# A change to a kernel

A Trainium2 kernel in raw Bass for eight cores. Each change is traced through the code before it is run; then its result is given, and at the end why.

## The inputs

From the reference program:

~~~python
D_MODEL = 1024
BATCH = 16
SEQ = 4096
DEPTH = 1
PLE_DIM = 256
CHUNK = 128
A_WIDTH = 1024
A_GROUPS = 8
A_GROUP_DIM = A_WIDTH // A_GROUPS
B_WIDTH = 1024
B_CONV = 31
FFN_DIM = 2816
FFN_CONV = 3
IN_COLS = 2 * A_WIDTH + 2 * B_WIDTH + 2 * D_MODEL
EPS_RMS = 1e-6
EPS_LN = 1e-5
kernel_name = "hybrid_gmlp_conformer_gated_block"
def setup_inputs(seed: int = 0) -> dict:
    key = jax.random.key(seed)
    ks = jax.random.split(key, 32)
    f32 = jnp.float32
    def nrm(k, shape, scale):
        return jax.random.normal(k, shape, f32) * scale
    def gain(k, shape):
        return 1.0 + 0.01 * jax.random.normal(k, shape, f32)
    L = DEPTH
    return {
        "x": jax.random.normal(ks[0], (BATCH, SEQ, D_MODEL), f32),
        "p": jax.random.normal(ks[1], (DEPTH, BATCH, SEQ, PLE_DIM), f32),
        "g_mix": gain(ks[2], (L, D_MODEL)),
        "w_in": nrm(ks[3], (L, D_MODEL, IN_COLS), D_MODEL ** -0.5),
        "ln_v_g": gain(ks[4], (L, A_WIDTH)),
        "ln_v_b": nrm(ks[5], (L, A_WIDTH), 0.01),
        "w_s": nrm(ks[6], (L, A_GROUPS, CHUNK, CHUNK), CHUNK ** -0.5),
        "b_s": 1.0 + 0.1 * jax.random.normal(ks[7], (L, A_GROUPS, CHUNK), f32),
        "w_a_out": nrm(ks[8], (L, A_WIDTH, D_MODEL), A_WIDTH ** -0.5),
        "conv_b_w": nrm(ks[9], (L, B_CONV, B_WIDTH), B_CONV ** -0.5),
        "conv_b_b": nrm(ks[10], (L, B_WIDTH), 0.01),
        "ln_b_g": gain(ks[11], (L, B_WIDTH)),
        "ln_b_b": nrm(ks[12], (L, B_WIDTH), 0.01),
        "w_b_out": nrm(ks[13], (L, B_WIDTH, D_MODEL), B_WIDTH ** -0.5),
        "w_o": nrm(ks[14], (L, D_MODEL, D_MODEL), D_MODEL ** -0.5),
        "g_ffn": gain(ks[15], (L, D_MODEL)),
        "w_up": nrm(ks[16], (L, D_MODEL, 2 * FFN_DIM), D_MODEL ** -0.5),
        "ffn_conv_w": nrm(ks[17], (L, FFN_CONV, 2 * FFN_DIM), FFN_CONV ** -0.5),
        "ffn_conv_b": nrm(ks[18], (L, 2 * FFN_DIM), 0.01),
        "w_down": nrm(ks[19], (L, FFN_DIM, D_MODEL), FFN_DIM ** -0.5),
        "g_pg": gain(ks[20], (L, D_MODEL)),
        "w_pg": nrm(ks[21], (L, D_MODEL, D_MODEL), D_MODEL ** -0.5),
        "w_ple": nrm(ks[22], (L, PLE_DIM, D_MODEL), PLE_DIM ** -0.5),
        "g_ple": gain(ks[23], (L, D_MODEL)),
        "g_final": gain(ks[24], (D_MODEL,)),
    }
~~~

## The kernel

This version passes the check below. Parts that the changes do not touch are left out, as marked.

~~~python
import numpy as np
import concourse.bass as bass
import concourse.mybir as mybir
from concourse.bass_utils import run_bass_kernel_spmd
F32 = mybir.dt.float32
BF16 = mybir.dt.bfloat16
U8 = mybir.dt.uint8
AF = mybir.ActivationFunctionType
ALU = mybir.AluOpType
D = 1024
FF = 2816
NFC = 22
T = 512
EPS_RMS = 1e-6
EPS_LN = 1e-5
SAME_ENGINE_SYNC = True
OPT_TINY = True
OPT_CAST = True
OPT_SQ = False
# ... lines 20 to 32 stand in the diff
        n = int(np.prod(shape))
        self.nbytes = n * esz
        ap = arena[0:parts, off:off + n * esz].bitcast(dt)
        if len(shape) == 2:
            ap = ap.rearrange("p (a b) -> p a b", a=shape[0])
        elif len(shape) == 3:
            ap = ap.rearrange("p (a b c) -> p a b c", a=shape[0], b=shape[1])
# ... lines 40 to 43 left out
    def r(self, i=None, n=1):
        if i is None:
            return (self.off, self.nbytes)
        return (self.off + i * self.slot_bytes, n * self.slot_bytes)
# ... lines 48 to 55 left out
        assert w is v or (type(v) in (int, float, str, bool) and w == v) or repr(w) == repr(v), ("late-bound closure variable changed", fn.__code__.co_firstlineno)
class Prog:
# ... lines 58 to 61 left out
        self.lastw = {}
        self.readers = {}
        self.dcnt = {}
        self.small_base = small_base
        self.pe_names = []
    def cells(self, rng):
        if isinstance(rng, tuple) and isinstance(rng[0], str):
            return [rng]
        off, n = rng
        g = 32 if off >= self.small_base else 256
        return [("sb", g, c) for c in range(off // g, (off + n - 1) // g + 1)]
    def _deps(self, eng, reads, writes):
        need = {}
        def add(ev):
            if ev is None:
                return
            sem, val, src = ev
            if src == eng and (eng == "pe" or not SAME_ENGINE_SYNC):
                return
            if need.get(sem, 0) < val:
# ... lines 82 to 91 left out
        wd = self.waited[eng]
        for sem, val in need.items():
            if wd.get(sem, 0) < val:
                wd[sem] = val
                out.append((sem, val))
# ... lines 97 to 105 left out
    def op(self, eng, fns, reads, writes, fresh=False, tag=None):
        if not isinstance(fns, (list, tuple)):
            fns = [fns]
        if fresh:
            for w in writes:
                for c in self.cells(w):
                    assert c not in self.lastw or self.readers.get(c), ("overwriting unread data", c)
        waits = self._deps(eng, reads, writes)
        self.cnt[eng] += 1
        ev = (eng, self.cnt[eng], eng)
        self.ops[eng].append((waits, [_snap(f) for f in fns], (eng, 1), tag))
        self._commit(ev, reads, writes)
    def dma(self, sem, fn, reads, writes, eng="sp"):
        waits = self._deps(eng, reads, writes)
        self.dcnt[sem] = self.dcnt.get(sem, 0) + 16
        ev = (sem, self.dcnt[sem], "dma")
        self.ops[eng].append((waits, [_snap(fn)], (sem, 16), None))
        self._commit(ev, reads, writes)
        return ev
    def wait_all(self, eng, evs):
        waits = []
        wd = self.waited[eng]
        for sem, val, _ in evs:
            if wd.get(sem, 0) < val:
                wd[sem] = val
                waits.append((sem, val))
        self.ops[eng].append((waits, [], None, None))
def build_nc(n_seq, tps):
# ... lines 134 to 136 left out
    x_d = nc.dram_tensor("x", [ntok, D], F32, kind="ExternalInput").ap()
    p_d = nc.dram_tensor("p", [ntok, 256], F32, kind="ExternalInput").ap()
    w_in_d = nc.dram_tensor("w_in", [D, 6144], F32, kind="ExternalInput").ap()
    w_a_d = nc.dram_tensor("w_a_out", [D, D], F32, kind="ExternalInput").ap()
    w_b_d = nc.dram_tensor("w_b_out", [D, D], F32, kind="ExternalInput").ap()
    w_o_d = nc.dram_tensor("w_o", [D, D], F32, kind="ExternalInput").ap()
    w_up_d = nc.dram_tensor("w_up", [D, 2 * FF], F32, kind="ExternalInput").ap()
    w_dn_d = nc.dram_tensor("w_down", [FF, D], F32, kind="ExternalInput").ap()
# ... lines 145 to 155 stand in the diff
    arena = nc.alloc_sbuf_tensor("arena", [128, total], U8)
    cur = [0]
    def alloc(nbytes):
        o = cur[0]
        cur[0] += (nbytes + 511) // 512 * 512
        return o
    def buf(shape, dt, off=None):
        esz = 4 if dt == F32 else 2
        n = int(np.prod(shape)) * esz
        if off is None:
            off = alloc(n)
        return Buf(arena, off, shape, dt, esz)
    XBS = [buf([4, 1024], F32) for _ in range(2)]
    HT = buf([8, 512], BF16)
    WS = [buf([4096], BF16) for _ in range(NSLOT)]
    a1 = alloc(24576)
    GUT = buf([8, 512], BF16, a1)
# ... lines 173 to 190 stand in the diff
    OUTB = buf([4, 1024], F32, a2)
    HBT = [buf([1024], BF16) for _ in range(2)]
    JUNK = buf([1024], BF16)
    JUNKF = buf([1024], F32)
    PIN = buf([4, 256], F32)
    PBF = buf([4, 256], BF16)
    PT = buf([2, 512], BF16)
    GPLEB = buf([1024], F32)
    GFINB = buf([1024], F32)
    WST = buf([8, 128], BF16)
# ... lines 201 to 207 stand in the diff
    def sbuf_small(shape, dt=F32):
        esz = 4 if dt == F32 else 2
        n = int(np.prod(shape)) * esz
        o = cur[0]
        cur[0] += (n + 31) // 32 * 32
        return Buf(arena, o, shape, dt, esz)
    CV = sbuf_small([NCV])
    MHALF = sbuf_small([8])
    EPSB = sbuf_small([1])
    NSC = {k: [[sbuf_small([1]) for _ in range(3)] for _ in range(4)] for k in ("n1a", "n1b", "n2", "n3", "fin")}
# ... lines 218 to 223 stand in the diff
    SSP = sbuf_small([8])
    SP4 = sbuf_small([4])
    assert cur[0] <= total, (cur[0], total)
    ps = nc.alloc_psum_tensor("ps", [128, 4096], F32)
    def bank(b):
        return ps[:, b * 512:(b + 1) * 512]
    def bank_bf(b):
        return ps[:, b * 512:(b + 1) * 512].bitcast(BF16)
    P = Prog(small_base)
# ... lines 233 to 239 stand in the diff
    def wsrc(w_ap, c0, ncol):
        v = w_ap.rearrange("(kc p) n -> p kc n", p=128)
        return lambda kc0, nkc, _v=v, _c0=c0, _n=ncol: _v[:, kc0:kc0 + nkc, _c0:_c0 + _n]
    blocks = []
    def add_simple(w_ap, c0, gbase=None, nk=8, k0=0):
        src = wsrc(w_ap, c0, 512)
        pieces = []
        kc = 0
        while kc < nk:
            n = min(2, nk - kc)
            pieces.append((kc, n, 0, 512, (lambda a, b, _s=src, _k0=k0: _s(a + _k0, b))))
            kc += n
# ... lines 252 to 257 stand in the diff
    for i in range(2):
        add_simple(w_in_d, 5120 + 512 * i, CV_GMIX)
        add_simple(w_b_d, 512 * i)
    for i in range(2):
        add_simple(w_o_d, 512 * i)
    sple = w_ple_d.rearrange("(kc p) n -> p kc n", p=128)
    blocks.append(dict(nk=2, ncol=1024, gbase=None,
                       pieces=[(kc, 1, 0, 1024, (lambda a, b, _s=sple: _s[:, a:a + b, :])) for kc in range(2)]))
    for i in range(11):
        sg = wsrc(w_up_d, 256 * i, 256)
        sv = wsrc(w_up_d, FF + 256 * i, 256)
        pieces = []
        for kc in range(0, 8, 4):
            pieces.append((kc, 4, 0, 256, sg))
            pieces.append((kc, 4, 256, 256, sv))
        blocks.append(dict(nk=8, ncol=512, pieces=pieces, gbase=CV_GFFN))
    for tsg in range(2):
        for half in range(2):
            for (k0, nk) in ((0, 8), (8, 8), (16, 6)):
                add_simple(w_dn_d, 512 * half, None, nk=nk, k0=k0)
                if tsg == 1:
                    blocks[-1]["scr"] = len(blocks) - 1 - 6
    for i in range(2):
# ... lines 281 to 287 stand in the diff
    def slot_view(s, blk):
        nk, ncol = blk["nk"], blk["ncol"]
        return WS[s].ap[:, 0:nk * ncol].rearrange("p (k n) -> p k n", k=nk)
# ... lines 291 to 297 stand in the diff
        seen = set()
        for (kc0, nkc, col0, ncl, src) in blk["pieces"]:
            if (col0, ncl) in seen:
                continue
            seen.add((col0, ncl))
            sap = src(0, nk) if blk["nk"] != 2 or ncol != 1024 else src(0, 2)
            P.dma("cvb%d" % b, (lambda e, _o=dstv[:, :, col0:col0 + ncl], _i=sap: e.dma_start(out=_o, in_=_i)),
                  reads=[], writes=[], eng="pool")
        P.lastw[("dr", b)] = ("cvb%d" % b, P.dcnt["cvb%d" % b], "dma")
        P.readers[("dr", b)] = []
    def pump_convert(upto):
        while conv_issued[0] < min(upto, NBLK):
            record_convert(conv_issued[0])
            conv_issued[0] += 1
    def record_load(n):
        tile_i, b = divmod(n, NBLK)
        s = n % NSLOT
        blk = blocks[b]
        nel = blk["nk"] * blk["ncol"]
# ... lines 317 to 322 stand in the diff
    def pump():
        while wstate["issued"] < nblk_total and wstate["issued"] <= wstate["released"] + NSLOT:
            record_load(wstate["issued"])
            wstate["issued"] += 1
    wnext = [0]
    def get_block():
        n = wnext[0]
        wnext[0] += 1
        pump()
        assert wstate["issued"] > n, "weight block not loadable (slot not released)"
        blk = blocks[n % NBLK]
        s = n % NSLOT
        return n, slot_view(s, blk), (WS[s].off, blk["nk"] * blk["ncol"] * 2)
    def release(n):
        assert n == wstate["released"] + 1, (n, wstate["released"])
        wstate["released"] = n
        pump()
    def mm_group(bk, pairs, reads, out_ap=None, first=True, last=True, tag=None):
        o = bank(bk) if out_ap is None else out_ap
        fns = []
# ... lines 343 to 362 left out
    def norm_apply(xbuf, ts, kind, tag, scale=True):
# ... lines 364 to 366 left out
        bk = next_bank()
        pv = bank_bf(bk).rearrange("p (c t) -> p c t", c=8)
        fns = [(lambda e, c=c: e.transpose(pv[:, c, :], hb.ap[:, c * 128:(c + 1) * 128], IDENT.ap)) for c in range(8)]
        P.op("pe", fns, reads=[hb.r(), IDENT.r()], writes=[("ps", bk)], fresh=True, tag=tag)
        gb = {"n1a": CV_GMIX, "n1b": CV_GMIX, "n2": CV_GFFN, "n3": CV_GPG}[kind]
        for c in range(8):
            if c < 4 or not OPT_D:
                P.op("act", (lambda e, c=c: e.activation(out=HT.ap[:, c, ts * 128:(ts + 1) * 128], in_=pv[:, c, :], func=AF.Identity,
                                                         scale=cvcol(gb, c))),
                     reads=[("ps", bk), CV.r()], writes=[(HT.off + c * 1024 + ts * 256, 256)])
            else:
# ... lines 378 to 390 stand in the diff
    fin = P.dcnt["cst"]
    for c in list(P.lastw):
        ev = P.lastw[c]
        if ev[0] == "cst":
            P.lastw[c] = ("cst", fin, "dma")
    P.op("pool", (lambda e: e.memset(ONES.ap, 1.0)), reads=[], writes=[ONES.r()])
    P.op("pool", (lambda e: e.memset(ONESB.ap, 1.0)), reads=[], writes=[ONESB.r()])
    P.op("pool", (lambda e: e.memset(MHALF.ap, -0.5)), reads=[], writes=[MHALF.r()])
    P.op("pool", (lambda e: e.memset(EPSB.ap, EPS_LN)), reads=[], writes=[EPSB.r()])
    P.op("pool", (lambda e: e.affine_select(out=IDENT.ap, in_=ONESB.ap, pattern=[[-1, 128]], compare_op=ALU.is_equal,
# ... lines 401 to 403 left out
    P.op("pool", (lambda e: e.affine_select(out=wsm, in_=wst_stage, pattern=[[0, 8], [1, 128]], compare_op=ALU.is_ge,
                                            fill=0.0, base=0, channel_multiplier=-1)),
         reads=[(GV.off, 4096)], writes=[(GV.off + 4096, 4096)])
    P.op("dve", (lambda e: e.tensor_copy(out=WST.ap, in_=wsm)), reads=[(GV.off + 4096, 4096)], writes=[WST.r()])
    wsm2 = arena[:, GV.off + 4096:GV.off + 8192].bitcast(F32)
    for h in range(2):
        P.op("pe", [lambda e, h=h: e.matmul(bank(h), lhsT=ONES.ap, rhs=wsm2[:, h * 512:(h + 1) * 512], start=True, stop=True)],
             reads=[(GV.off + 4096, 4096), ONES.r()], writes=[("ps", h)])
    for g in range(8):
# ... lines 413 to 419 stand in the diff
        P.dma("xl%d" % (ti % 2), (lambda e: e.dma_start(out=xb.ap, in_=x_d[ti * T:(ti + 1) * T, :].rearrange("(ts p) d -> p ts d", p=128))),
              reads=[], writes=[xb.r()])
    def n1kind(ti):
        return "n1a" if ti % 2 == 0 else "n1b"
    def load_p(ti):
        P.dma("pl", (lambda e: e.dma_start(out=PIN.ap, in_=p_d[ti * T:(ti + 1) * T, :].rearrange("(ts p) d -> p ts d", p=128))),
# ... lines 426 to 429 left out
    for ts in range(4):
        norm_stats(XBS[0], ts, n1kind(0))
    for ts in range(4):
        norm_apply(XBS[0], ts, n1kind(0), "n1T")
    for ti in range(ntile):
        tt = ti % tps
# ... lines 436 to 442 stand in the diff
        vb = [get_block(), get_block()]
        def v_ts(ts):
# ... lines 445 to 451 stand in the diff
                                                                             in_=bank(bk), func=AF.Gelu)),
                     reads=[("ps", bk)], writes=[GV.r(ts % 2)])
            bn, mv, lv = BN[ts % 2], MV[ts % 2], LV[ts % 2]
            for half in range(2):
                P.op("dve", (lambda e, gv=gv, half=half, bn=bn: e.bn_stats(out=bn.ap[:, half * 6:(half + 1) * 6],
                                                                          in_=gv[:, half * 512:(half + 1) * 512])),
                     reads=[GV.r(ts % 2)], writes=[bn.r()])
            P.op("dve", (lambda e, bn=bn, mv=mv: e.bn_aggr(out=mv.ap, in_=bn.ap)), reads=[bn.r()], writes=[mv.r()])
            P.op("dve", (lambda e, mv=mv, lv=lv: e.tensor_scalar(out=lv.ap[:, 0:1], in0=mv.ap[:, 1:2], scalar1=EPS_LN,
# ... lines 461 to 464 left out
            P.op("dve", (lambda e, gv=gv, mv=mv, lv=lv, ts=ts: e.tensor_scalar(out=NBF.ap[:, ts, :], in0=gv, scalar1=mv.ap[:, 0:1],
                                                                            scalar2=lv.ap[:, 1:2], op0=ALU.subtract, op1=ALU.mult)),
                 reads=[GV.r(ts % 2), mv.r(), lv.r()], writes=[NBF.r(ts)])
        for ts in range(4):
            v_ts(ts)
        release(vb[0][0])
        release(vb[1][0])
        bk = next_bank()
        pv = bank_bf(bk).rearrange("p (c t) -> p c t", c=2)
        fns = [(lambda e, ts=ts, kc=kc, pv=pv: e.transpose(pv[:, kc, ts * 128:(ts + 1) * 128], PBF.ap[:, ts, kc * 128:(kc + 1) * 128], IDENT.ap))
# ... lines 475 to 553 stand in the diff
                fns.append(lambda e, o=o, g=g, ts=ts: e.matmul(o, lhsT=NBF.ap[:, ts, g * 128:(g + 1) * 128], rhs=WST.ap[:, g, :],
                                                              start=True, stop=True))
            P.op("pe", fns, reads=[NBF.r(), WST.r()], writes=[("ps", bk)], fresh=True, tag="mix")
            q = g % 2
            bv = bank(bk).rearrange("p (a t) -> p a t", a=4)
            tv = SQ.ap[:, q, :].rearrange("p (a t) -> p a t", a=4)
            bb = BSB.ap[:, g:g + 1, :].broadcast_to([128, 4, 128])
            P.op("dve", (lambda e, bv=bv, tv=tv, bb=bb, g=g: e.scalar_tensor_tensor(out=tv, in0=bv, scalar=cvcol(CV_LNVG, g), in1=bb,
                                                                                   op0=ALU.mult, op1=ALU.add)),
                 reads=[("ps", bk), BSB.r(g), CV.r()], writes=[SQ.r(q)])
            P.op("dve", (lambda e, g=g, q=q: e.tensor_tensor(out=UMT.ap[:, g, :], in0=SQ.ap[:, q, :], in1=GUT.ap[:, g, :], op=ALU.mult)),
                 reads=[SQ.r(q), GUT.r(g)], writes=[UMT.r(g)])
        def u_blk(blk_i, with_mix):
            n, wv, wr = get_block()
            for j in range(4):
                bk = next_bank()
                mm_group(bk, [(wv[:, kc, j * 128:(j + 1) * 128], HT.ap[:, kc, :]) for kc in range(8)], reads=[HT.r(), wr], tag="u")
                c = blk_i * 4 + j
                P.op("act", (lambda e, c=c, bk=bk: e.activation(out=GUT.ap[:, c, :], in_=bank(bk), func=AF.Gelu)),
                     reads=[("ps", bk)], writes=[GUT.r(c)])
                if with_mix:
                    mix_g(j)
# ... lines 576 to 593 stand in the diff
                    bg = next_bank()
# ... lines 595 to 603 stand in the diff
                                 first=True, last=False, tag="yout")
                        mm_group(by, [(ww[:, kc, j * 128:(j + 1) * 128], ACT_T.ap[:, kc, :]) for kc in range(6, 8)], reads=[ACT_T.r(6, 2), wrw],
                                 first=False, last=True, tag="yout")
                    else:
# ... lines 608 to 624 stand in the diff
        out_branch(SCT, True)
        wo = [get_block(), get_block()]
        for ts in range(4):
            wbk = {}
            if ts == 0:
                for half in range(2):
                    n, wv, wr = wo[half]
                    wbk[half] = next_bank()
                    mm_group(wbk[half], [(MGT.ap[:, kc, 0:128], wv[:, kc, :]) for kc in range(6)], reads=[MGT.r(0, 6), wr],
                             first=True, last=False, tag="wo")
            for half in range(2):
                n, wv, wr = wo[half]
                if ts == 0:
                    bk = wbk[half]
                    mm_group(bk, [(MGT.ap[:, kc, 0:128], wv[:, kc, :]) for kc in range(6, 8)], reads=[MGT.r(6, 2), wr],
                             first=False, last=True, tag="wo")
# ... lines 641 to 655 left out
        n, wv, wr = get_block()
        for ts in range(4):
# ... lines 658 to 667 left out
        for i in range(11):
            n, wv, wr = get_block()
            for q in range(2):
                j = 2 * i + q
                accs = []
                for which in range(2):
# ... lines 674 to 681 left out
                    P.op("act", (lambda e, acc=acc, bk=bk, w2=w2, jj=jj: e.activation(out=acc, in_=bank(bk), func=AF.Identity,
                                                                                   scale=w2, bias=cvcol(CV_FCB, jj))),
# ... lines 684 to 708 left out
        for ts in range(4):
# ... lines 710 to 714 left out
        P.op("pool", (lambda e: e.tensor_tensor(out=SP4.ap, in0=SP4.ap, in1=MHALF.ap[:, 0:4], op=ALU.pow)),
             reads=[SP4.r(), MHALF.r()], writes=[SP4.r()])
        for ts in range(4):
            P.op("dve", (lambda e, ts=ts: e.scalar_tensor_tensor(out=PEN.ap[:, ts, :], in0=PEN.ap[:, ts, :], scalar=SP4.ap[:, ts:ts + 1],
                                                                in1=GPLEB.ap, op0=ALU.mult, op1=ALU.mult)),
                 reads=[PEN.r(ts), SP4.r(), GPLEB.r()], writes=[PEN.r(ts)])
        if ti + 1 < ntile:
            for ts in range(4):
                norm_stats(XBS[(ti + 1) % 2], ts, n1kind(ti + 1))
# ... lines 724 to 733 stand in the diff
                        mm_group(bks[ts], [(HMT.ap[:, k0 + kc, ts * 128:(ts + 1) * 128], wv[:, kc, :]) for kc in range(nk)],
                                 reads=[HMT.r(k0, nk), wr], first=(k0 == 0), last=(k0 == 16), tag="down")
                        if k0 == 16:
                            xs = XB.ap[:, ts, half * 512:(half + 1) * 512]
                            P.op("dve", (lambda e, xs=xs, bk=bks[ts]: e.tensor_tensor(out=xs, in0=xs, in1=bank(bk), op=ALU.add)),
                                 reads=[("ps", bks[ts]), XB.r(ts)], writes=[XB.r(ts)])
                            if half == 1:
                                norm_stats(XB, ts, "n3")
                    release(n)
# ... lines 743 to 749 left out
        def pg_ts(ts):
            for half in range(2):
                n, wv, wr = wpg[half]
# ... lines 753 to 787 left out
        for ts in range(4):
            norm_stats(XB, ts, "fin")
        for ts in range(4):
# ... lines 791 to 800 left out
    with contextlib.ExitStack() as es:
# ... lines 802 to 804 left out
        def replay(e, key):
            for waits, fns, inc, tag in P.ops[key]:
# ... lines 807 to 818 left out
        def _(e):
            replay(e, "sp")
        @block.tensor
        def _(e):
            replay(e, "pe")
        @block.scalar
        def _(e):
            replay(e, "act")
        @block.vector
        def _(e):
            replay(e, "dve")
        @block.gpsimd
        def _(e):
            replay(e, "pool")
    return nc
def prep_shared(inp):
    f = lambda a: np.ascontiguousarray(np.asarray(a, dtype=np.float32))
# ... lines 836 to 854 stand in the diff
    x = np.asarray(inputs["x"], dtype=np.float32)
    p = np.asarray(inputs["p"], dtype=np.float32)[0]
    bsz, seq, _ = x.shape
    ncores = 8
    n_seq = bsz // ncores
    tps = seq // T
# ... lines 861 to 871 left out
~~~

## The check

Each version is built for the chip and then run in the instruction-level simulator with its race detector on. The run must end, and the outputs must be finite and agree with the reference within bounds. A version can fail by a data race, a semaphore race, a deadlock, NaN or inf, wrong values, a read of memory that it has not written, or a refusal by the build. The simulator fills memory that was never written with NaN and refuses most reads of bytes that still belong to an earlier tile.

## Change 1, to the kernel above

~~~diff
--- before.py
+++ after.py
@@ -20,13 +20,16 @@
 OPT_D = False
 NSLOT = 5
 NSTG = 2
-CV_GMIX, CV_GFFN, CV_GPG, CV_LNBG, CV_LNBB, CV_CBB = 0, 8, 16, 24, 32, 40
-CV_CBW = 48
-CV_FCW = CV_CBW + 8 * 31
+CV_GMIX, CV_GFFN, CV_GPG = 0, 8, 16
+CV_FCW = 24
 CV_FCB = CV_FCW + 3 * 44
 CV_LNVG = CV_FCB + 44
 CV_LNVB = CV_LNVG + 8
 NCV = CV_LNVB + 8
+PH = 4
+NU = 36
+NCONV = 9
+R_PLE, R_FIN, R_LNBG, R_LNBB, R_CBB = range(5)
 class Buf:
     def __init__(self, arena, off, shape, dt, esz, parts=128):
         self.off, self.shape, self.esz = off, tuple(shape), esz
@@ -145,11 +148,12 @@
     w_pg_d = nc.dram_tensor("w_pg", [D, D], F32, kind="ExternalInput").ap()
     w_ple_d = nc.dram_tensor("w_ple", [256, D], F32, kind="ExternalInput").ap()
     cv_d = nc.dram_tensor("cv", [128, NCV], F32, kind="ExternalInput").ap()
-    rows_d = nc.dram_tensor("rows", [4, D], F32, kind="ExternalInput").ap()
+    rows_d = nc.dram_tensor("rows", [5, D], F32, kind="ExternalInput").ap()
     bs_d = nc.dram_tensor("bs", [1, 1024], F32, kind="ExternalInput").ap()
     wst_d = nc.dram_tensor("wst", [128, 8, 128], F32, kind="ExternalInput").ap()
     out_d = nc.dram_tensor("out", [ntok, D], F32, kind="ExternalOutput").ap()
-    NBLK = 44
+    wt_d = nc.dram_tensor("wt", [128, 32 * NU], F32, kind="ExternalInput").ap()
+    NBLK = 44 + NCONV
     scr_d = nc.dram_tensor("wscr", [NBLK, 128, 4096], BF16, kind="Internal").ap()
     total = nc.sbuf_bytes_remaining - 64
     total -= total % 64
@@ -173,18 +177,20 @@
     UMT = buf([8, 512], BF16, a1 + 8192)
     NBF = buf([4, 1024], BF16, a1 + 16384)
     HMT = buf([22, 512], BF16, a1)
-    MGT = buf([8, 512], BF16, a1)
-    GLUT = buf([8, 542], BF16)
+    SCT = buf([8, 512], BF16, a1)
+    MGT = buf([8, 512], BF16, a1 + 8192)
+    SIL = buf([4, 1024], BF16, a1 + 16384)
+    GP = buf([32, 136], BF16)
     a2 = alloc(20480)
-    CB = buf([8, 512], F32, a2)
+    CO = buf([4, 1024], F32, a2)
+    TB = buf([2, 512], F32, a2)
     SQ = buf([2, 512], F32, a2 + 16384)
     PEN = buf([4, 1024], F32, a2)
     SG = buf([2, 512], F32, a2 + 16384)
-    STAT = buf([3, 512], F32)
-    SCT = buf([8, 512], BF16)
     a3 = alloc(16384)
     T1 = buf([8, 512], F32, a3)
     GV = buf([2, 1024], F32, a3)
+    GS = buf([8, 4, 128], BF16, a3 + 8192)
     ACC = buf([4, 512], F32, a3)
     GEL = buf([2, 512], F32, a3 + 8192)
     SGP = buf([2, 512], F32, a3 + 12288)
@@ -201,7 +207,11 @@
     IDENT = buf([128], BF16)
     ONESB = buf([128], BF16)
     ONES = buf([128], F32)
-    DG = [buf([128], BF16) for _ in range(8)]
+    LNBG = buf([1024], F32)
+    LNBB = buf([1024], F32)
+    CBBR = buf([1024], F32)
+    WT = buf([32 * NU], BF16)
+    DELTA = buf([32], BF16)
     BSB = buf([8, 128], F32)
     small_base = cur[0]
     cur[0] = small_base
@@ -218,6 +228,9 @@
     BN = [sbuf_small([12]) for _ in range(2)]
     MV = [sbuf_small([2]) for _ in range(2)]
     LV = [sbuf_small([2]) for _ in range(2)]
+    BNB = [sbuf_small([12]) for _ in range(4)]
+    MVB = [sbuf_small([2]) for _ in range(4)]
+    LVB = [sbuf_small([2]) for _ in range(4)]
     HAL = sbuf_small([2, 44])
     HC = sbuf_small([2, 44])
     TMPH = sbuf_small([44])
@@ -233,7 +246,7 @@
     bank_rr = [0]
     def next_bank():
         b = bank_rr[0]
-        bank_rr[0] = (b + 1) % 6
+        bank_rr[0] = (b + 1) % 8
         return b
     def cvcol(base, j):
         return CV.ap[:, base + j:base + j + 1]
@@ -252,6 +265,8 @@
         blocks.append(dict(nk=nk, ncol=512, pieces=pieces, gbase=gbase))
     for c0 in (1024, 1536, 2048, 3072, 2560, 3584, 0, 512):
         add_simple(w_in_d, c0, CV_GMIX)
+    for i in range(NCONV):
+        blocks.append(dict(nk=32, ncol=128, gbase=None, pieces=[], conv=i))
     for i in range(2):
         add_simple(w_in_d, 4096 + 512 * i, CV_GMIX)
         add_simple(w_a_d, 512 * i)
@@ -281,7 +296,7 @@
         add_simple(w_pg_d, 512 * i, CV_GPG)
     assert len(blocks) == NBLK
     sem_names = ["pe", "act", "dve", "pool", "cst", "xl0", "xl1", "pl", "os"] + \
-        ["wl%d" % i for i in range(NSLOT)] + ["cvb%d" % i for i in range(NBLK)]
+        ["wl%d" % i for i in range(NSLOT)] + ["cvb%d" % i for i in range(NBLK)] + ["gp0", "gp1", "wt"]
     sems = {}
     nblk_total = NBLK * ntile
     wstate = dict(issued=0, released=-1, stg=0, ceng=0)
@@ -291,7 +306,7 @@
     conv_issued = [0]
     def record_convert(b):
         blk = blocks[b]
-        if blk.get("scr", b) != b:
+        if blk.get("scr", b) != b or "conv" in blk:
             return
         nk, ncol = blk["nk"], blk["ncol"]
         dstv = scr_d[b, :, 0:nk * ncol].rearrange("p (k n) -> p k n", k=nk)
@@ -317,6 +332,16 @@
         srange = (WS[s].off, nel * 2)
         if tile_i == 0:
             pump_convert(b + 9)
+        if "conv" in blk and tile_i == 0:
+            r0 = blk["conv"] * 128
+            P.op("dve", (lambda e, _o=WS[s].ap.rearrange("p (u c) -> p u c", c=32),
+                         _i=WT.ap[:, r0:r0 + 128].rearrange("p (u c) -> p u c", c=1).broadcast_to([128, 128, 32]),
+                         _d=DELTA.ap.rearrange("p (u c) -> p u c", u=1).broadcast_to([128, 128, 32]):
+                         e.tensor_tensor(out=_o, in0=_i, in1=_d, op=ALU.mult)),
+                 reads=[WT.r(), DELTA.r()], writes=[srange])
+            P.dma("cvb%d" % b, (lambda e, _o=scr_d[b, :, :], _i=WS[s].ap: e.dma_start(out=_o, in_=_i)),
+                  reads=[srange], writes=[("dr", b)])
+            return
         sb = blk.get("scr", b)
         P.dma("wl%d" % s, (lambda e, _o=WS[s].ap[:, 0:nel], _i=scr_d[sb, :, 0:nel]: e.dma_start(out=_o, in_=_i)),
               reads=[("dr", sb)], writes=[srange])
@@ -378,13 +403,14 @@
                 P.op("dve", (lambda e, c=c: e.tensor_scalar(out=HT.ap[:, c, ts * 128:(ts + 1) * 128], in0=pv[:, c, :],
                                                             scalar1=cvcol(gb, c), scalar2=None, op0=ALU.mult)),
                      reads=[("ps", bk), CV.r()], writes=[(HT.off + c * 1024 + ts * 256, 256)])
+    P.dma("wt", (lambda e: e.dma_start(out=WT.ap, in_=wt_d[:, :])), reads=[], writes=[WT.r()], eng="pool")
     pump_convert(9)
     cst_evs = []
     def cdma(out_ap, in_ap, wr):
         cst_evs.append(P.dma("cst", (lambda e, _o=out_ap, _i=in_ap: e.dma_start(out=_o, in_=_i)), reads=[], writes=[wr]))
     cdma(CV.ap, cv_d[:, :], CV.r())
-    cdma(GPLEB.ap, rows_d[2:3, :].partition_broadcast(128), GPLEB.r())
-    cdma(GFINB.ap, rows_d[3:4, :].partition_broadcast(128), GFINB.r())
+    for row, dst in ((R_PLE, GPLEB), (R_FIN, GFINB), (R_LNBG, LNBG), (R_LNBB, LNBB), (R_CBB, CBBR)):
+        cdma(dst.ap, rows_d[row:row + 1, :].partition_broadcast(128), dst.r())
     cdma(arena[:, BSB.off:BSB.off + 4096].bitcast(F32), bs_d[0:1, :].partition_broadcast(128), BSB.r())
     wst_stage = arena[:, GV.off:GV.off + 4096].bitcast(F32).rearrange("p (g t) -> p g t", g=8)
     cdma(wst_stage, wst_d[:, :, :], (GV.off, 4096))
@@ -413,7 +439,11 @@
         P.op("dve", (lambda e, g=g: e.scalar_tensor_tensor(out=BSB.ap[:, g, :], in0=bank(g // 4)[:, (g % 4) * 128:(g % 4 + 1) * 128],
                                                           scalar=cvcol(CV_LNVB, g), in1=BSB.ap[:, g, :], op0=ALU.mult, op1=ALU.add)),
              reads=[("ps", g // 4), BSB.r(g), CV.r()], writes=[BSB.r(g)])
-    onesrow = arena[0:1, ONES.off:ONES.off + 512].bitcast(F32)
+    P.op("dve", (lambda e: e.tensor_tensor(out=DELTA.ap, in0=IDENT.ap[:, 0:32], in1=IDENT.ap[:, 32:64], op=ALU.add)),
+         reads=[IDENT.r()], writes=[DELTA.r()])
+    for i in range(2, 4):
+        P.op("dve", (lambda e, i=i: e.tensor_tensor(out=DELTA.ap, in0=DELTA.ap, in1=IDENT.ap[:, 32 * i:32 * i + 32], op=ALU.add)),
+             reads=[DELTA.r(), IDENT.r()], writes=[DELTA.r()])
     out_evs = []
     def load_x(ti):
         xb = XBS[ti % 2]
@@ -436,7 +466,7 @@
         r0 = ti * T
         XB = XBS[ti % 2]
         if tt == 0:
-            P.op("pool", (lambda e: e.memset(GLUT.ap[:, :, 0:30], 0.0)), reads=[], writes=[GLUT.r()])
+            P.op("pool", (lambda e: e.memset(GP.ap[:, :, 0:8], 0.0)), reads=[], writes=[("gph",)])
             P.op("pool", (lambda e: e.memset(HC.ap, 0.0)), reads=[], writes=[HC.r()])
         if ti + 1 < ntile:
             load_x(ti + 1)
@@ -445,7 +475,7 @@
             gv = GV.ap[:, ts % 2, :]
             for half in range(2):
                 n, wv, wr = vb[half]
-                bk = (6 + half) if ts == 0 else next_bank()
+                bk = next_bank()
                 mm_group(bk, [(HT.ap[:, kc, ts * 128:(ts + 1) * 128], wv[:, kc, :]) for kc in range(8)],
                          reads=ht_ts(ts) + [wr], tag="v")
                 P.op("act", (lambda e, gv=gv, half=half, bk=bk: e.activation(out=gv[:, half * 512:(half + 1) * 512],
@@ -475,79 +505,40 @@
                for ts in range(4) for kc in range(2)]
         P.op("pe", fns, reads=[PBF.r(), IDENT.r()], writes=[("ps", bk)], fresh=True, tag="pT")
         P.op("act", (lambda e, pv=pv: e.copy(out=PT.ap, in_=pv)), reads=[("ps", bk)], writes=[PT.r()])
-        def build_diag(idx):
-            dg = DG[idx % 8]
-            P.op("dve", (lambda e: e.tensor_scalar(out=dg.ap, in0=IDENT.ap, scalar1=cvcol(CV_CBW, idx), scalar2=None, op0=ALU.mult)),
-                 reads=[IDENT.r(), CV.r()], writes=[dg.r()])
+        def spread(h):
+            gsem = "gp%d" % h
+            c0 = 4 * h
+            for i in range(PH):
+                for q in range(4):
+                    dst = GP.ap[32 * i:32 * i + 32, :, :].rearrange("p (c q) n -> p c q n", q=4)[:, c0:c0 + 4, q, 8:136]
+                    src = GS.ap[32 * q:32 * q + 32, c0:c0 + 4, i, :]
+                    P.dma(gsem, (lambda e, dst=dst, src=src: e.dma_start(out=dst, in_=src)),
+                          reads=[GS.r(c0, 4)], writes=[("gp", i, h, q)])
+            for i in range(PH):
+                for q in range(4):
+                    P.lastw[("gp", i, h, q)] = (gsem, P.dcnt[gsem], "dma")
+        def gp_keys(h):
+            return [("gp", i, h, q) for i in range(PH) for q in range(4)]
         for blk_i in range(2):
-            if blk_i == 1:
-                for idx in range(8):
-                    build_diag(idx)
             na, wa, wra = get_block()
             ng, wg, wrg = get_block()
             for j in range(4):
                 c = blk_i * 4 + j
-                bka = 6 if c == 0 else next_bank()
+                bka = next_bank()
                 mm_group(bka, [(wa[:, kc, j * 128:(j + 1) * 128], HT.ap[:, kc, :]) for kc in range(8)], reads=[HT.r(), wra], tag="a")
-                bkg = 7 if c == 0 else next_bank()
+                bkg = next_bank()
                 mm_group(bkg, [(wg[:, kc, j * 128:(j + 1) * 128], HT.ap[:, kc, :]) for kc in range(8)], reads=[HT.r(), wrg], tag="gl")
                 q = c % 2
                 P.op("act", (lambda e, q=q, bkg=bkg: e.activation(out=SQ.ap[:, q, :], in_=bank(bkg), func=AF.Sigmoid)),
                      reads=[("ps", bkg)], writes=[SQ.r(q)])
-                P.op("dve", (lambda e, q=q, c=c, bka=bka: e.tensor_tensor(out=GLUT.ap[:, c, 30:542], in0=bank(bka), in1=SQ.ap[:, q, :],
-                                                                         op=ALU.mult)),
-                     reads=[("ps", bka), SQ.r(q)], writes=[GLUT.r(c)])
+                P.op("dve", (lambda e, q=q, c=c, bka=bka: e.tensor_tensor(out=GS.ap[:, c, :, :], in0=bank(bka).rearrange("p (n i) -> p i n", i=PH),
+                                                                         in1=SQ.ap[:, q, :].rearrange("p (n i) -> p i n", i=PH), op=ALU.mult)),
+                     reads=[("ps", bka), SQ.r(q)], writes=[GS.r(c)])
             release(na)
             release(ng)
-        def lnc_pre(c):
-            P.op("dve", (lambda e, c=c: e.tensor_tensor(out=CB.ap[:, c, :], in0=CB.ap[:, c, :], in1=RSTD, op=ALU.mult)),
-                 reads=[CB.r(c), STAT.r(2)], writes=[CB.r(c)])
-            P.op(("pool" if c % 2 == 0 else "dve"), (lambda e, c=c: e.tensor_tensor(out=CB.ap[:, c, :], in0=CB.ap[:, c, :], in1=MEAN, op=ALU.add)),
-                 reads=[CB.r(c), STAT.r(0)], writes=[CB.r(c)])
-        def lnc_silu(c):
-            P.op("act", (lambda e, c=c: e.activation(out=SCT.ap[:, c, :], in_=CB.ap[:, c, :], func=AF.Silu,
-                                                     scale=cvcol(CV_LNBG, c), bias=cvcol(CV_LNBB, c))),
-                 reads=[CB.r(c), CV.r()], writes=[SCT.r(c)])
-        pend_stats = None
-        def stats_mm(c, first, last):
-            P.op("pe", [lambda e, c=c, first=first, last=last: e.matmul(bank(6), lhsT=ONES.ap, rhs=CB.ap[:, c, :], start=first, stop=last)],
-                 reads=[CB.r(c), ONES.r()], writes=[("ps", 6)], tag="stats")
-            P.op("pe", [lambda e, c=c, first=first, last=last: e.matmul(bank(7), lhsT=ONES.ap, rhs=SQ.ap[:, c % 2, :], start=first, stop=last)],
-                 reads=[SQ.r(c % 2), ONES.r()], writes=[("ps", 7)])
-        for c in range(8):
+            spread(blk_i)
+        def mix_g(g):
             bk = next_bank()
-            for k in range(31):
-                dg = DG[(c * 31 + k) % 8]
-                if c * 31 + k >= 8:
-                    build_diag(c * 31 + k)
-                P.op("pe", [lambda e, dg=dg, c=c, k=k, bk=bk: e.matmul(bank(bk), lhsT=dg.ap, rhs=GLUT.ap[:, c, k:k + 512],
-                                                                     start=(k == 0), stop=(k == 30))],
-                     reads=[dg.r(), GLUT.r(c)], writes=[("ps", bk)], tag=("conv" if k == 0 else None))
-            if pend_stats is not None:
-                stats_mm(pend_stats, pend_stats == 0, False)
-            P.op("act", (lambda e, c=c, bk=bk: e.activation(out=CB.ap[:, c, :], in_=bank(bk), func=AF.Identity, bias=cvcol(CV_CBB, c))),
-                 reads=[("ps", bk), CV.r()], writes=[CB.r(c)])
-            P.op("act", (lambda e, c=c: e.activation(out=SQ.ap[:, c % 2, :], in_=CB.ap[:, c, :], func=AF.Square)),
-                 reads=[CB.r(c)], writes=[SQ.r(c % 2)])
-            pend_stats = c
-        stats_mm(7, False, True)
-        P.op("pool", (lambda e: e.tensor_copy(out=GLUT.ap[:, :, 0:30], in_=GLUT.ap[:, :, 512:542])), reads=[GLUT.r()], writes=[GLUT.r()])
-        MEAN, VAR, RSTD = STAT.ap[:, 0, :], STAT.ap[:, 1, :], STAT.ap[:, 2, :]
-        P.op("dve", (lambda e: e.tensor_scalar(out=MEAN, in0=bank(6), scalar1=1.0 / D, scalar2=None, op0=ALU.mult)),
-             reads=[("ps", 6)], writes=[STAT.r(0)])
-        if OPT_SQ:
-            P.op("act", (lambda e: e.activation(out=VAR, in_=bank(6), func=AF.Square, scale=1.0 / D)), reads=[("ps", 6)], writes=[STAT.r(1)])
-        else:
-            P.op("dve", (lambda e: e.tensor_tensor(out=VAR, in0=MEAN, in1=MEAN, op=ALU.mult)), reads=[STAT.r(0)], writes=[STAT.r(1)])
-        P.op("dve", (lambda e: e.scalar_tensor_tensor(out=VAR, in0=bank(7), scalar=1.0 / D, in1=VAR, op0=ALU.mult, op1=ALU.subtract)),
-             reads=[("ps", 7), STAT.r(1)], writes=[STAT.r(1)])
-        P.op("act", (lambda e: e.activation(out=VAR, in_=VAR, func=AF.Sqrt, bias=EPSB.ap, scale=1.0)),
-             reads=[STAT.r(1), EPSB.r()], writes=[STAT.r(1)])
-        P.op("dve", (lambda e: e.reciprocal(out=RSTD, in_=VAR)), reads=[STAT.r(1)], writes=[STAT.r(2)])
-        P.op("dve", (lambda e: e.scalar_tensor_tensor(out=MEAN, in0=MEAN, scalar=-1.0, in1=RSTD, op0=ALU.mult, op1=ALU.mult)),
-             reads=[STAT.r(0), STAT.r(2)], writes=[STAT.r(0)])
-        def mix_g(g):
-            bk = (6 + g) if g < 2 else next_bank()
             fns = []
             for ts in range(4):
                 o = bank(bk)[:, ts * 128:(ts + 1) * 128]
@@ -576,18 +567,81 @@
                     if j >= 1:
                         mix_g(4 + j - 1)
             return n
-        for c in range(4):
-            lnc_pre(c)
         release(u_blk(0, False))
         release(u_blk(1, True))
         mix_g(7)
-        for c in range(4, 8):
-            lnc_pre(c)
+        cblk = {}
+        def conv_block(b):
+            if b not in cblk:
+                cblk[b] = get_block()
+            return cblk[b]
+        for c in range(8):
+            bk = next_bank()
+            bv = bank(bk).rearrange("p (j c) -> p j c", j=PH)
+            for q in range(4):
+                g = 4 * c + q
+                fns = []
+                rd = {}
+                for k in range(9):
+                    b, mi = divmod(g * 9 + k, 32)
+                    n, wv, wr = conv_block(b)
+                    rd[b] = (wr[0] + mi * 256, 256) if b not in rd else (rd[b][0], rd[b][1] + 256)
+                    w_k = wv[:, mi, :].rearrange("p (j c) -> p j c", j=PH)
+                    fns.append(lambda e, o=bv[:, :, 32 * q:32 * q + 32], l=GP.ap[:, g, 8 - k:136 - k], r=w_k, k=k:
+                               e.matmul(o, lhsT=l, rhs=r, start=(k == 0), stop=(k == 8)))
+                P.op("pe", fns, reads=gp_keys(c // 4) + [("gph",)] + list(rd.values()), writes=[("ps", bk)], fresh=(q == 0), tag="conv")
+                for b in sorted(cblk):
+                    if (b + 1) * 32 <= (g + 1) * 9 and cblk[b][0] > wstate["released"]:
+                        release(cblk[b][0])
+            bb = CBBR.ap[:, c * 128:(c + 1) * 128].rearrange("p (j c) -> p j c", j=1).broadcast_to([128, PH, 128])
+            P.op("dve", (lambda e, c=c, bv=bv, bb=bb: e.tensor_tensor(out=CO.ap[:, :, c * 128:(c + 1) * 128], in0=bv, in1=bb, op=ALU.add)),
+                 reads=[("ps", bk), CBBR.r()], writes=[(CO.off + j * 4096 + c * 512, 512) for j in range(PH)])
+            if c % 4 == 3:
+                h = c // 4
+                for j in range(PH):
+                    P.op("dve", (lambda e, j=j, h=h: e.bn_stats(out=BNB[j].ap[:, h * 6:(h + 1) * 6], in_=CO.ap[:, j, h * 512:(h + 1) * 512])),
+                         reads=[(CO.off + j * 4096 + h * 2048, 2048)], writes=[BNB[j].r()])
+        P.op("pool", (lambda e: e.tensor_copy(out=GP.ap[:, :, 0:8], in_=GP.ap[:, :, 128:136])),
+             reads=gp_keys(0) + gp_keys(1), writes=[("gph",)])
+        def ln_j(j):
+            bn, mv, lv = BNB[j], MVB[j], LVB[j]
+            P.op("dve", (lambda e, bn=bn, mv=mv: e.bn_aggr(out=mv.ap, in_=bn.ap)), reads=[bn.r()], writes=[mv.r()])
+            P.op("dve", (lambda e, mv=mv, lv=lv: e.tensor_scalar(out=lv.ap[:, 0:1], in0=mv.ap[:, 1:2], scalar1=EPS_LN,
+                                                              scalar2=None, op0=ALU.add)),
+                 reads=[mv.r()], writes=[lv.r()])
+            P.op("pool", (lambda e, lv=lv: e.tensor_tensor(out=lv.ap[:, 1:2], in0=lv.ap[:, 0:1], in1=MHALF.ap[:, 0:1], op=ALU.pow)),
+                 reads=[lv.r(), MHALF.r()], writes=[lv.r()])
+        def ln_apply(j):
+            mv, lv = MVB[j], LVB[j]
+            P.op("dve", (lambda e, mv=mv, j=j: e.scalar_tensor_tensor(out=CO.ap[:, j, :], in0=CO.ap[:, j, :], scalar=mv.ap[:, 0:1], in1=LNBG.ap,
+                                                                     op0=ALU.subtract, op1=ALU.mult)),
+                 reads=[CO.r(j), mv.r(), LNBG.r()], writes=[CO.r(j)])
+            P.op("dve", (lambda e, lv=lv, j=j: e.scalar_tensor_tensor(out=CO.ap[:, j, :], in0=CO.ap[:, j, :], scalar=lv.ap[:, 1:2], in1=LNBB.ap,
+                                                                     op0=ALU.mult, op1=ALU.add)),
+                 reads=[CO.r(j), lv.r(), LNBB.r()], writes=[CO.r(j)])
+        def ln_silu(j):
+            P.op("act", (lambda e, j=j: e.activation(out=SIL.ap[:, j, :], in_=CO.ap[:, j, :], func=AF.Silu)),
+                 reads=[CO.r(j)], writes=[SIL.r(j)])
+        def sil_transpose(c2):
+            bk = next_bank()
+            pv = bank_bf(bk).rearrange("p (c j n) -> p c j n", c=2, j=PH)
+            fns = [(lambda e, c=c, j=j, pv=pv: e.transpose(pv[:, c, j, :], SIL.ap[:, j, (2 * c2 + c) * 128:(2 * c2 + c + 1) * 128], IDENT.ap))
+                   for c in range(2) for j in range(PH)]
+            P.op("pe", fns, reads=[SIL.r(), IDENT.r()], writes=[("ps", bk)], fresh=True, tag="silT")
+            for c in range(2):
+                dst = SCT.ap[:, 2 * c2 + c, :].rearrange("p (n j) -> p n j", j=PH)
+                src = pv[:, c, :, :].rearrange("p j n -> p n j")
+                if c == 0:
+                    P.op("act", (lambda e, dst=dst, src=src: e.copy(out=dst, in_=src)), reads=[("ps", bk)], writes=[SCT.r(2 * c2 + c)])
+                else:
+                    P.op("dve", (lambda e, dst=dst, src=src: e.tensor_copy(out=dst, in_=src)), reads=[("ps", bk)], writes=[SCT.r(2 * c2 + c)])
+        for j in range(PH):
+            ln_j(j)
         def out_branch(ACT_T, is_b):
             for blk_i in range(2):
                 if blk_i == 1 and not is_b:
-                    for c in range(8):
-                        lnc_silu(c)
+                    for j in range(PH):
+                        ln_silu(j)
                 ngt, wgt, wrgt = get_block()
                 nw, ww, wrw = get_block()
                 def gate(j):
@@ -595,9 +649,15 @@
                     mm_group(bg, [(wgt[:, kc, j * 128:(j + 1) * 128], HT.ap[:, kc, :]) for kc in range(8)], reads=[HT.r(), wrgt], tag="gate")
                     return bg
                 bgs = {0: gate(0), 1: gate(1), 2: gate(2)}
+                if is_b and blk_i == 0:
+                    for c2 in range(4):
+                        sil_transpose(c2)
                 for j in range(4):
                     m = blk_i * 4 + j
                     bg = bgs[j]
+                    q = m % 2
+                    P.op("act", (lambda e, q=q, bg=bg: e.activation(out=SG.ap[:, q, :], in_=bank(bg), func=AF.Sigmoid)),
+                         reads=[("ps", bg)], writes=[SG.r(q)])
                     by = next_bank()
                     if m == 0:
                         mm_group(by, [(ww[:, kc, j * 128:(j + 1) * 128], ACT_T.ap[:, kc, :]) for kc in range(6)], reads=[ACT_T.r(0, 6), wrw],
@@ -608,17 +668,16 @@
                         mm_group(by, [(ww[:, kc, j * 128:(j + 1) * 128], ACT_T.ap[:, kc, :]) for kc in range(8)], reads=[ACT_T.r(), wrw], tag="yout")
                     if j + 3 < 4:
                         bgs[j + 3] = gate(j + 3)
-                    q = m % 2
-                    P.op("act", (lambda e, q=q, bg=bg: e.activation(out=SG.ap[:, q, :], in_=bank(bg), func=AF.Sigmoid)),
-                         reads=[("ps", bg)], writes=[SG.r(q)])
                     if not is_b:
                         P.op("dve", (lambda e, q=q, m=m, by=by: e.tensor_tensor(out=T1.ap[:, m, :], in0=bank(by), in1=SG.ap[:, q, :], op=ALU.mult)),
                              reads=[("ps", by), SG.r(q)], writes=[T1.r(m)])
+                        if blk_i == 0:
+                            ln_apply(j)
                     else:
-                        P.op("dve", (lambda e, q=q, m=m, by=by: e.tensor_tensor(out=STAT.ap[:, q, :], in0=bank(by), in1=SG.ap[:, q, :], op=ALU.mult)),
-                             reads=[("ps", by), SG.r(q)], writes=[STAT.r(q)])
-                        P.op("dve", (lambda e, q=q, m=m: e.tensor_tensor(out=MGT.ap[:, m, :], in0=T1.ap[:, m, :], in1=STAT.ap[:, q, :], op=ALU.add)),
-                             reads=[T1.r(m), STAT.r(q)], writes=[MGT.r(m)])
+                        P.op("dve", (lambda e, q=q, m=m, by=by: e.tensor_tensor(out=TB.ap[:, q, :], in0=bank(by), in1=SG.ap[:, q, :], op=ALU.mult)),
+                             reads=[("ps", by), SG.r(q)], writes=[TB.r(q)])
+                        P.op("dve", (lambda e, q=q, m=m: e.tensor_tensor(out=MGT.ap[:, m, :], in0=T1.ap[:, m, :], in1=TB.ap[:, q, :], op=ALU.add)),
+                             reads=[T1.r(m), TB.r(q)], writes=[MGT.r(m)])
                 release(ngt)
                 release(nw)
         out_branch(UMT, False)
@@ -724,10 +783,7 @@
         for tsg in range(2):
             tss = (2 * tsg, 2 * tsg + 1)
             for half in range(2):
-                if tsg == 0 and half == 0:
-                    bks = {tss[0]: 6, tss[1]: 7}
-                else:
-                    bks = {ts: next_bank() for ts in tss}
+                bks = {ts: next_bank() for ts in tss}
                 for (k0, nk) in ((0, 8), (8, 8), (16, 6)):
                     n, wv, wr = get_block()
                     for ts in tss:
@@ -836,19 +892,21 @@
     col8 = lambda v: f(v).reshape(8, 128).T
     cv = np.concatenate([
         col8(inp["g_mix"][0]), col8(inp["g_ffn"][0]), col8(inp["g_pg"][0]),
-        col8(inp["ln_b_g"][0]), col8(inp["ln_b_b"][0]), col8(inp["conv_b_b"][0]),
-        f(inp["conv_b_w"][0]).reshape(31, 8, 128).transpose(2, 1, 0).reshape(128, 8 * 31),
         f(inp["ffn_conv_w"][0]).reshape(3, 44, 128).transpose(2, 0, 1).reshape(128, 3 * 44),
         f(inp["ffn_conv_b"][0]).reshape(44, 128).T,
         col8(inp["ln_v_g"][0]), col8(inp["ln_v_b"][0]),
     ], axis=1)
     assert cv.shape == (128, NCV)
-    rows = np.stack([f(inp["ln_v_g"][0]), f(inp["ln_v_b"][0]), f(inp["g_ple"][0]), f(inp["g_final"])], axis=0)
+    rows = np.stack([f(inp["g_ple"][0]), f(inp["g_final"]), f(inp["ln_b_g"][0]), f(inp["ln_b_b"][0]), f(inp["conv_b_b"][0])], axis=0)
+    wcb = f(inp["conv_b_w"][0])
+    wt = np.zeros((PH, 32, 32, NU), np.float32)
+    for i in range(PH):
+        wt[i, :, :, i:i + 31] = wcb[::-1].reshape(31, 32, 32).transpose(2, 1, 0)
     return {
         "w_in": f(inp["w_in"][0]), "w_a_out": f(inp["w_a_out"][0]), "w_b_out": f(inp["w_b_out"][0]),
         "w_o": f(inp["w_o"][0]), "w_up": f(inp["w_up"][0]), "w_down": f(inp["w_down"][0]),
         "w_pg": f(inp["w_pg"][0]), "w_ple": f(inp["w_ple"][0]),
-        "cv": f(cv), "rows": f(rows), "bs": f(inp["b_s"][0]).reshape(1, 1024),
+        "cv": f(cv), "rows": f(rows), "wt": f(wt).reshape(128, 32 * NU), "bs": f(inp["b_s"][0]).reshape(1, 1024),
         "wst": f(np.transpose(f(inp["w_s"][0]), (2, 0, 1))),
     }
 def kernel(**inputs):
~~~

### Trace

1. The hunks, in order.
- Constants: the conv and LN-b columns leave `CV`; `PH=4`, `NU=36`, `NCONV=9`.
- DRAM: `rows` has 5 rows, `wt` is new at [128, 1152], `NBLK` = 53.
- a1/a2/a3 overlays: `SCT` on `GUT`, `MGT` on `UMT`, `SIL` on `NBF`, `CO`/`TB` at a2, `GS` at a3+8192; `GP` replaces `GLUT`; `STAT` goes.
- `DG` goes; `LNBG`, `LNBB`, `CBBR`, `WT`, `DELTA`, `BNB/MVB/LVB` are new.
- `next_bank` cycles over 8 banks.
- Nine conv blocks (8..16); semaphores `gp0`, `gp1`, `wt`; `record_convert` skips the conv blocks.
- `record_load`: in tile 0 DVE builds the conv block in its slot and SP stores it.
- `WT` load, five row loads, `DELTA`, halo memset under `("gph",)`, v banks from rotation.
- GLU into `GS`, `spread` DMAs into `GP`; the old conv and its stats go.
- New conv matmuls, `bn_stats`, `ln_j`, `ln_apply`, `ln_silu`, `sil_transpose`.
- `out_branch`: sigmoid moved earlier, `TB` used; down banks from rotation; host packing.

2. Space. Removed at 512-byte rounding: `GLUT` 8704, `STAT` 6144, `SCT` 8192, `DG` 4096, together 27136. Added: `GP` 8704, three rows 12288, `WT` 2560, `DELTA` 512, together 24064. `CV` also shrinks, so the arena needs less. Semaphores: 9+5+53+3 = 70, under the 256 on the core, of which some are reserved.

3. Conv arithmetic. `GS[p, c, i, n]` holds token 4n+i. `spread` puts channel 128c+32q+c' of phase i on partition 32i+c', group g = 4c+q, column 8+n. Matmul k uses `GP.ap[:, g, 8 - k:136 - k]`, so token 4(n−k)+i feeds output token 4n+j, with lag 4k+j−i. Flat weight index g·9+k gives `WT` column (g·9+k)·4+j = 36g+4k+j, so u = 4k+j. The host sets `wt[i, c', g, i+t] = w[30−t]`, so t = u−i is the lag. Lag 30 with i=3, j=1 needs k=8, which is included. 9·128 = 1152 = 32·36. `DELTA[p, c]` is 1 where p mod 32 = c. The dst view `(n j)` in `sil_transpose` restores token order 4n+j. `(x−mean)·g·rstd + b` is the layer norm. The indices agree.

4. Are the conv blocks ready and released in order? Block 8 is issued once `released` reaches 3, inside the tile loop, after `DELTA` is recorded. The build reads `WT.r()`, last written on `wt` at 16. That load casts fp32 to bf16 and is issued with `eng="pool"`, the queue that the Trainium skill, "DMA: Bandwidth & Descriptors", requires for a cast. The store reads `srange` and writes `("dr", b)` on its own `cvb%d`, a single DMA reaching 16. Tile 1 loads wait on it through `reads=[("dr", sb)]`. Releases: g=3 covers indices 27..35, and 32 ≤ 36 frees block 0 while block 1 stays held; g=7 gives 72 ≥ 64 for block 1; g=31 gives 288 ≥ 288 for block 8. At most two of five slots are held, and the order assert in `release` is met.

5. Can a partial count on `gp0` satisfy a wait? Sixteen DMAs raise it to 256 in tile 0. `P.lastw[("gp", i, h, q)] = (gsem, P.dcnt[gsem], "dma")` lifts every key to 256, so the conv waits for all of them. All sixteen read `GS.r(c0, 4)`, and `need` keeps the largest value, so a later writer of those bytes (`T1` m=4..7) also needs 256. In tile 1 the first DMA writes a key whose last writer stands at 256, so SP waits before adding more. Only full counts are waited on.

6. Halo. The memset writes `("gph",)` and the conv matmuls read it. The Pool copy reads both sets of `gp_keys` and writes `("gph",)`, after the PE readers. The next tile's DMAs write columns 8:136 under keys the copy has read. Columns 0:8 and 8:136 together cover everything read, so no unwritten byte of `GP` is touched.

7. Conv PSUM. Four groups q share one bank, each `start=(k == 0)` to `stop=(k == 8)`, one after the other on disjoint columns. A start clears written-bits, not data, and no earlier group is still open. One DVE add then reads the bank, as its only PSUM input.

8. Overlays. `SIL` is written in branch a, block 1, after `mix_g(7)` read `NBF`. All four `ln_apply(j)` are recorded in block 0. `SCT` overwrites `GUT` after the mix products. `MGT` overwrites `UMT` only in branch b. `TB` overwrites `CO[0]` after `ln_silu(0)`. Each is a byte range that `cells` tracks.

9. Bank rotation in branch b, block 0, starting at bank B. Gates take B..B+2, transposes B+3..B+6, `by` for j=0 takes B+7. `gate(3)` wraps to B, whose sigmoid is now recorded before `by = next_bank()`. For j=1 and j=2, `by` is B+1 and B+2, each just read by its sigmoid; j=3 takes B+3, read by the copies. The `fresh` assert holds, thanks to the moved sigmoid.

10. The evacuation in `sil_transpose`. One PE op fills bank `bk` with 2·4·128 = 1024 bf16, the whole bank on 128 partitions. Then:
`P.op("act", ... e.copy(out=dst, in_=src)), reads=[("ps", bk)], writes=[SCT.r(2 * c2 + c)])` for c=0, and
`P.op("dve", ... e.tensor_copy(out=dst, in_=src)), reads=[("ps", bk)], writes=[SCT.r(2 * c2 + c)])` for c=1.
Is either ordered after the other? Both wait on the same `pe` count. Their writes are `SCT.r(0)` and `SCT.r(1)` for c2=0, bytes a1..a1+1023 and a1+1024..a1+2047, which share no cell. Earlier users of those bytes are the GELU and mix ops, long before. Neither copy reads what the other writes. On ACT the neighbours are the silus before and the next copy after; on DVE they are the `T1` product for m=7 and the next copy. None links the two copies of one c2. Both name the bank only under `reads`. Lines 82 to 91 of `_deps` are left out; the printed `lastw`/`readers` tables and these declarations give no edge between two readers. The Trainium skill, "PSUM — Partial Sum Buffer", states that two engines on one bank and quadrant collide, reads against reads included, even on disjoint columns. Here ACT reads bytes 0..1023 and DVE bytes 1024..2047 of one bank on all four quadrants, released by one increment. The printed passing code avoids such pairs: `OPT_D = False` keeps all `norm_apply` reads on ACT, and `OPT_SQ = False` kept the ACT `VAR` square off bank 6. The conflict arises at c2=0 in tile 0 and again for c2=1..3.

11. Remaining places. The removed stats block held banks 6 and 7; the v, GLU, mix and down groups now rotate and are tracked by `("ps", bk)`. New lambdas bind loop variables as defaults, and `c2` is a function argument, so the closure check is met. Pool touches only SBUF. The `scr` index stays relative to `len(blocks)`.

12. Weighing. No printed line gives a build refusal, a deadlock or an unwritten read before branch b, and the values trace correctly. The one fault found is the unordered ACT and DVE read of one PSUM bank in `sil_transpose`, present on every tile. The version is expected to build and then stop on that bank conflict in tile 0.

Verdict before the run: it fails with a data race (chance of passing: 27 in 100).

### Result

The version failed with a data race.

~~~text
PsumBankConflict: PSUM bank conflict (core 0): DVE READ(ps) and the earlier Activation READ(ps) both use PSUM bank 0, partitions 0-31, and nothing orders them: the earlier instruction is Activation instruction #74 and engine DVE is only synchronized with Activation instructions through #73.
Prior Instruction I-33720 : ACT TensorCopy out=[dt.bfloat16@arena_set+40960:[[106368, 128], [1, 512]]] in=[dt.bfloat16@ps_set:[[8192, 128], [1, 128], [128, 4]]]  update:S[s_act]++1
Current Instruction I-41777 : DVE TensorCopy out=[dt.bfloat16@arena_set+41472:[[106368, 128], [1, 512]]] in=[dt.bfloat16@ps_set+512:[[8192, 128], [1, 128], [128, 4]]]  update:S[s_dve]++1
~~~

## Trying a fix

Step 10 found this fault. Activation instruction #74 is the `e.copy` for c=0, writing SCT at +40960; the DVE `tensor_copy` for c=1 writes +41472 and reads `ps_set+512`. Both read PSUM bank 0, and DVE knows Activation only through #73. One reading engine per bank is needed.

~~~diff
--- before.py
+++ after.py
@@ -632,5 +632,5 @@
                 dst = SCT.ap[:, 2 * c2 + c, :].rearrange("p (n j) -> p n j", j=PH)
                 src = pv[:, c, :, :].rearrange("p j n -> p n j")
-                if c == 0:
+                if c2 % 2 == 0:
                     P.op("act", (lambda e, dst=dst, src=src: e.copy(out=dst, in_=src)), reads=[("ps", bk)], writes=[SCT.r(2 * c2 + c)])
                 else:
~~~

Both copies of one transposed bank now sit on one engine: ACT for c2 = 0 and 2, DVE for 1 and 3. The four banks are distinct, so neighbouring calls share none, and the next PE write still waits for the recorded readers. Space, destinations and instruction counts stay the same. Of the other banks, those whose readers are all printed each have readers on one engine. The remaining risk lies after this point: the branch b overlays, wrapped banks and tile 1, which the stopped run never reached. Chance of passing: 86 in 100.

The patched version passed the check.

The run confirms that the patched version passes the check; it was not run on a chip. The patch cures the fault: both reads of a transposed bank are in one engine's stream, so no pair across engines remains. It gives up only the overlap of ACT and DVE within a bank; different banks can still be read by both. One reading engine per bank is one cure and not, as was written before the run, a need: a wait that orders the two reads would also meet the rule. `norm_apply` has the same split under `c < 4 or not OPT_D`, which `OPT_D = False` keeps off.

## Why change 1 failed

The rule comes from the Trainium skill, "PSUM — Partial Sum Buffer": two engines may not touch one bank and quadrant unordered, reads against reads and disjoint columns included. On a chip, reads that overlap in time would do harm too: that page reports a collision error and mostly wrong data for colliding readers. Before the change these lines did not exist.

The trace in hindsight. Step 10 decided it, and the passing run bears it out: only the engine of the copies changed. One sentence of step 10 is false: the ACT op just before the first copy is not a silu but the sigmoid of m=7, since `ln_silu` is recorded at the head of branch a, block 1, before that block's four sigmoids. The `T1` product for m=7 reads that sigmoid's `SG`, which fits DVE being synchronised through #73; it does not order the copy, #74, so the verdict is unaffected. Step 10 rested on the left-out body of `_deps` for the claim that readers are not ordered against each other; the message settles that. Step 5 is also inexact about `T1`: the DMAs on `gp0` read the bytes of m=4 and m=5 only, and those of m=6 and m=7 are read by the DMAs on `gp1`. Its largest-value reasoning also leaned on the left-out body, and so did the forecast's claim that the next PE write waits for the recorded readers. The patched version keeps the conv indices, the `gp0`/`gp1` counts, the halo and the bank rotation unchanged, and its outputs passed in the simulator, which supports steps 3 to 9.

To carry over. When the evacuation of one PSUM bank is split between ACT and DVE, check whether anything orders the two reads: a tracker that links only writers and readers leaves them concurrent, and disjoint columns of the same bank and quadrant still collide.
